# Hybrid attention and mLSTM block with top-4 routed 32-expert feed-forward

A Trainium2 kernel in raw Bass, and a series of changes to it. Each change is traced through the code, then its result is given.

The kernel runs one program per engine and orders the programs with counting semaphores. After the mLSTM and attention heads, a merge and a residual add, 32 experts run as a pipeline: gpsimd gathers and scatters rows, the tensor engine does `gate_up` and `down`, the vector engine does `select`, `rows` and `swiglu`, and the scalar engine does `sigmoid`, `weighted` and `act_rows`. Each stage raises a semaphore whose awaited count is a formula in the turn number. Many steps whose results later work of the same engine uses go through a `Chain`, which adds up at build time how often its semaphore will have been raised. A branch on `flag` repeats the experts over further blocks of 128 slots, each engine that needs one using a separate chain there.

## The inputs

The reference program's inputs, by name, type and shape:

~~~text
x: float32 [1, 512, 1024]
positions: int32 [1, 512]
g_mix: float32 [1, 1024]
w_in: float32 [1, 1024, 10760]
conv_qk: float32 [1, 4, 2048]
b_if: float32 [1, 8]
g_mlstm_norm: float32 [1, 1024]
w_attn_out: float32 [1, 512, 1024]
w_mlstm_out: float32 [1, 1024, 1024]
w_mix_out: float32 [1, 1024, 1024]
g_ffn: float32 [1, 1024]
w_router: float32 [1, 1024, 32]
b_router: float32 [1, 32]
w_gate_up: float32 [1, 32, 1024, 2048]
b_gate_up: float32 [1, 32, 2048]
w_down: float32 [1, 32, 1024, 1024]
b_down: float32 [1, 32, 1024]
g_final: float32 [1024]
~~~

## The kernel

This version passes the check below. Parts that the changes do not touch are left out, as marked.

~~~python
from contextlib import ExitStack
import numpy as np
import concourse.bass as bass
from concourse import mybir
F32 = mybir.dt.float32
BF16 = mybir.dt.bfloat16
I32 = mybir.dt.int32
U32 = mybir.dt.uint32
ALU = mybir.AluOpType
ACT = mybir.ActivationFunctionType
AX = mybir.AxisListType
P = 128
BANK = 512
NEG = -1.0e30
RMS_EPS = 1e-5
LN_EPS = 1e-5
ROPE_THETA = 500000.0
WINDOW0 = 128
SWIGLU_LIMIT = 7.0
SWIGLU_ALPHA = 1.702
TOP_K = 4
ABSENT = 4096
DMA = 16
STOP = 9
class Chain:
    def __init__(self, eng, sem):
        self.eng, self.sem, self.total, self.base, self.n = eng, sem, 0, 0, 0
    def begin(self, turn, per_turn):
        self.total += self.n
        self.per, self.base, self.n = per_turn, self.total + turn * per_turn, 0
    def end(self, turns):
        assert self.n == self.per, f"{self.n} steps in a turn, not {self.per}"
        self.total += turns * self.per
        self.base, self.n = self.total, 0
    def mark(self, ins):
        self.n += 1
        ins.then_inc(self.sem, 1)
    def settle(self):
        self.eng.wait_ge(self.sem, self.base + self.n)
    def step(self, ins):
        self.mark(ins)
        self.settle()
class Region:
    def __init__(self, nc, start, end):
        self.nc, self.at, self.end = nc, start, end
    def tensor(self, name, shape, dt=F32):
        size = 1
        for n in shape[1:]:
            size *= n
        size = -(-size * (2 if dt == BF16 else 4) // 32) * 32
        assert self.at + size <= self.end, f"{name}: {self.at + size} of {self.end}"
        t = self.nc.alloc_sbuf_tensor_at(name, shape, dt, offset=self.at)
        self.at += size
        return t
def hybrid_block(nc, x, positions, g_mix, w_in, conv_qk, b_if, g_mlstm_norm, w_attn_out, w_mlstm_out, w_mix_out,
                 g_ffn, w_router, b_router, w_gate_up, b_gate_up, w_down, b_down, g_final, out):
    _, T, D = x.shape
    NT = T // P
    KD = D // P
    E = w_router.shape[2]
    F = w_down.shape[2]
    F2 = 2 * F
    H = 4
    G = 3
    DH = 128
    MDH = D // H
    QK_SCALE = float(DH) ** -0.5
    MK_SCALE = float(MDH) ** -0.5
    TAPS = conv_qk.shape[1]
    CT = 2 * D // P
    ROT = DH // 4
    HALF = ROT // 2
    AW = G * H * DH
    AQ, AK, AV = 0, AW, 2 * AW
    MQ = 3 * AW
    MK, MV, MO, MI = MQ + D, MQ + 2 * D, MQ + 3 * D, MQ + 4 * D
    MF = MI + H
    GA = MF + H
    GM = GA + D
    assert T == BANK and DH == P and MDH == 2 * P and w_in.shape[2] == GM + D and F == D and E == 32
    def chunked(w):
        return w.rearrange("(k p) n -> p k n", p=P)
# ... lines 83 to 87 left out
    xn_rows = nc.dram_tensor("xn_rows", (T, D), F32).ap()
    y_rows = nc.dram_tensor("y_rows", (T * TOP_K, D), F32).ap()
# ... lines 90 to 107 left out
    GMIX, GFFN, GMEM = TAPS * CT, TAPS * CT + KD, TAPS * CT + 2 * KD
    RING = 12 * F2 * 4
# ... lines 110 to 117 left out
    VN = MDH + 2
    vN = mem.tensor("vN", [P, NT, VN])
    wexp = mem.tensor("wexp", [P, NT, T])
    AT = mem.tensor("AT", [P, NT, T])
# ... lines 122 to 151 left out
    SC = T + 2 * P
# ... lines 153 to 216 left out
    with ctx:
        ps = ctx.enter_context(nc.psum_tensor("ps", [P, 8, BANK], F32))
        def sem(name):
            return ctx.enter_context(nc.semaphore(name))
# ... lines 221 to 237 left out
        rot_ready, av_T, vh_ready, s_mm, smax_ready, exp_ready, pr_ready, pr_T, pT_act, pT_dve, pv_mm, att_ready = (
            sem(n) for n in ("rot_ready", "av_T", "vh_ready", "s_mm", "smax_ready", "exp_ready", "pr_ready", "pr_T", "pT_act",
                             "pT_dve", "pv_mm", "att_ready"))
        sg_ready, merged, mix_mm, h_ready = (sem(n) for n in ("sg_ready", "merged", "mix_mm", "h_ready"))
        h_square, h_var, h_std, hw_ready, hw_used, xn2T_ready, lg_mm, top_ready, gk_ready, memb_ready, pos_mm, tbl_ready = (
            sem(n) for n in ("h_square", "h_var", "h_std", "hw_ready", "hw_used", "xn2T_ready", "lg_mm",
                             "top_ready", "gk_ready", "memb_ready", "pos_mm", "tbl_ready"))
        late_tables, bias_ready, flag_ready, slot_ready = (sem(n) for n in ("late_tables", "bias_ready", "flag_ready", "slot_ready"))
        gu_in = [sem(f"gu_in{s}") for s in range(KD)]
        dn_in = [sem(f"dn_in{s}") for s in range(KD // 2)]
        gu_used, dn_used, te_ready, sel_ready, meta_mm, meta_ready, gathered, xg_T, xT_ready, up_read, gt_ready, sg_ready2, act_ready, act_T, actT_ready, gcur_ready, y_ready, y_stored = (
            sem(n) for n in ("gu_used", "dn_used", "te_ready", "sel_ready", "meta_mm", "meta_ready", "gathered", "xg_T", "xT_ready",
                             "up_read", "gt_ready", "sg_ready2", "act_ready", "act_T", "actT_ready", "gcur_ready", "y_ready", "y_stored"))
        all_stored, gfin_in, f_sum, f_square, f_var, f_std, o_ready, o_stored = (
            sem(n) for n in ("all_stored", "gfin_in", "f_sum", "f_square", "f_var", "f_std", "o_ready", "o_stored"))
        pool_over, dve_over, act_over = sem("pool_over"), sem("dve_over"), sem("act_over")
        y_in = [sem(f"y_in{i}") for i in range(NT)]
        xn_stored = [sem(f"xn_stored{i}") for i in range(NT)]
        TABLES = ("ident", "wif", "ce", "rows", "raw", "vN", "amask", "cmask", "slots", "sel")
        made = {name: n + 1 for n, name in enumerate(TABLES)}
        N_MEM, N_ATT, N_MRG = 8, 3 * G, 8
        ATT0 = N_MEM * H
        MRG0 = ATT0 + N_ATT * H
        MIX0 = MRG0 + N_MRG * (KD // 2)
        def mem_cols(h):
            return [c + MDH * h + P * u for c in (MQ, MK, MV, MO) for u in range(2)]
        def att_cols(h):
            return [c + H * DH * g + DH * h for c in (AQ, AK, AV) for g in range(G)]
        def col(expr):
            return bass.ds(expr, P)
        yfin = guw[:].rearrange("p (i a) n -> p i (a n)", i=NT)
        gfin = dnw[:, 0, :]
        def many(eng):
            eng.wait_ge(flag_ready, 1)
            return eng.value_load(flag[0:1, 0:1], min_val=0, max_val=1)
        def extra(b, e):
            return (b - 1) * E + e
        block = ctx.enter_context(nc.Block())
        @block.sync
        def _(sp):
# ... lines 278 to 284 left out
            nc.sync.dma_start(bcol[32:32 + H, :], b_if[:, H:2 * H].rearrange("a h -> h a")).then_inc(bif_in, DMA)
            sp.wait_ge(tables, made["wif"])
            nc.sync.dma_start(wif[:, :, 0:H], w_in_v[:, :, MI:MI + H]).then_inc(wif_in, DMA)
            nc.sync.dma_start(wif[:, :, 32:32 + H], w_in_v[:, :, MF:MF + H]).then_inc(wif_in, DMA)
# ... lines 289 to 309 left out
            def merge_tiles(b, before):
                at = [P * (2 * b + u) + k0 for u in range(2) for k0 in (GA, GM, 0, 0)]
                if not isinstance(b, int):
                    at = [sp.snap(a) for a in at]
                for u in range(2):
                    for j, w in enumerate((w_in_v, w_in_v, wa_v, wm_v)):
                        s = 4 * u + j
                        if j != 2:
                            sp.wait_ge(w_used, before + s + 1 + (j == 1))
                        nk = w.shape[1]
                        nc.sync.dma_start(wring[:, s, 0:nk * P].rearrange("p (k n) -> p k n", n=P),
                                          w[:, :, col(at[s])]).then_inc(w_in_slot[s], DMA)
            merge_tiles(0, ATT0 + N_ATT * (H - 1))
            with sp.Fori(1, KD // 2) as b:
                merge_tiles(b, MRG0 + N_MRG * (b - 1))
            for k in range(KD):
                sp.wait_ge(w_used, MRG0 + N_MRG * (KD // 2 - 1) + k + 1)
                nc.sync.dma_start(wring[:, k, :], wmix_v[:, k, :]).then_inc(w_in_slot[k], DMA)
            if STOP < 5:
                return
            sp.wait_ge(merged, KD)
            def load_gu(e, s):
                nc.sync.dma_start(guw[:, s, :], gu_v[:, bass.ds(e, 1), s, :].rearrange("p a n -> p (a n)")).then_inc(gu_in[s], DMA)
            def load_dn(e, s):
                nc.sync.dma_start(dnw[:, 2 * s:2 * s + 2, :],
                                  dn_v[:, bass.ds(e, 1), 2 * s:2 * s + 2, :].rearrange("p a k n -> p (a k) n")).then_inc(dn_in[s], DMA)
            def store_normed():
                for i in range(NT):
                    sp.wait_ge(hw_ready, i + 1)
                    nc.sync.dma_start(xn_v[:, i, :], xw[:, i % 2, :]).then_inc(xn_stored[i], DMA)
# ... lines 340 to 378 left out
        def _(pool):
            own = Chain(pool, pool_step)
            g = nc.gpsimd
            def table(name, ins):
                ins.then_inc(tables, 1)
                pool.wait_ge(tables, made[name])
            own.step(g.memset(ident[:], 0.0))
            table("ident", g.affine_select(out=ident[:], in_=ident[:], compare_op=ALU.not_equal, fill=1.0, base=0,
# ... lines 387 to 400 left out
            g.iota(m4[:], pattern=[[-1, P]], base=P, channel_multiplier=1).then_inc(m4_made, 1)
            pool.wait_ge(m4_made, 1)
            own.step(g.memset(bsp[32:64], 0.0))
            pool.wait_ge(brow_in, 6 * DMA)
            hi, lo = slice(64, P), slice(96, P)
            own.step(g.tensor_copy(bsp[0:E], brow[0:E]))
# ... lines 407 to 410 left out
            g.tensor_copy(bsp[lo], brow[lo]).then_inc(bias_ready, 1)
            pool.wait_ge(bias_ready, 1)
            own.step(g.memset(amask[:, :, 0:T + P], 0.0))
            m0, m1, m2 = amask[:, :, 0:T], amask[:, :, T:T + P], amask[:, :, T + P:SC]
# ... lines 415 to 418 left out
            own.step(g.affine_select(out=m1, in_=m1, compare_op=ALU.is_ge, fill=NEG, base=0,
                                     pattern=[[0, NT], [-1, P]], channel_multiplier=1))
            pool.wait_ge(m4_ready, 1)
            table("amask", g.affine_select(out=m2, in_=m2, compare_op=ALU.is_ge, fill=NEG, base=0,
                                  pattern=[[0, NT], [-1, P]], channel_multiplier=1))
# ... lines 424 to 428 left out
            for q in (0, 64):
                own.step(g.affine_select(out=sel[q:q + E], in_=sel[q:q + E], compare_op=ALU.not_equal, fill=1.0, base=0,
                                         pattern=[[-1, E], [0, P]], channel_multiplier=1))
            table("sel", g.affine_select(out=sel[96:P], in_=sel[96:P], compare_op=ALU.not_equal, fill=1.0, base=0,
                                  pattern=[[-1, E], [0, P]], channel_multiplier=1))
            own.settle()
            if STOP < 5:
                return
            pool.wait_ge(mix_mm, 2 * NT)
            own.step(g.memset(xg[:], 0.0))
            own.step(g.iota(iota_e[:], pattern=[[1, E]], base=0, channel_multiplier=0, allow_small_or_imprecise_dtypes=True))
            own.step(g.iota(iota_k[:], pattern=[[1, TOP_K]], base=0, channel_multiplier=0, allow_small_or_imprecise_dtypes=True))
            own.step(g.iota(tokf[:, 0, :], pattern=[[P, NT]], base=-ABSENT, channel_multiplier=1,
                            allow_small_or_imprecise_dtypes=True))
# ... lines 443 to 448 left out
            g.affine_select(out=tri[:], in_=onesb[:], compare_op=ALU.is_gt, fill=0.0, base=0,
                            pattern=[[1, P]], channel_multiplier=-1).then_inc(late_tables, 1)
            pool.wait_ge(tbl_ready, 4)
            for i in range(NT):
                pool.wait_ge(xn_stored[i], DMA)
            def table_of(e, m):
                pool.wait_ge(meta_mm, m)
                g.tensor_copy(te[:], tbl[:, bass.ds(e, 1), :, :].rearrange("p a i v -> p (a i) v")).then_inc(te_ready, 1)
            def gather(e, m, xi):
                pool.wait_ge(meta_ready, 2 * (m + 1))
                pool.wait_ge(gathered, DMA * xi)
                pool.wait_ge(xg_T, 2 * xi)
                own.step(g.tensor_copy(gidx[:], idx_of[:, bass.ds(e, 1), 0]))
                g.tensor_tensor(pool_tick[:], pool_tick[:], pool_tick[:], ALU.mult)
                g.indirect_dma_start(out=xg[:], out_offset=None, in_=xn_rows,
                                     in_offset=bass.IndirectOffsetOnAxis(ap=gidx[:, 0:1], axis=0),
                                     bounds_check=T - 1, oob_is_err=False).then_inc(gathered, DMA)
            def scatter(e, gi):
                pool.wait_ge(y_ready, 2 * (gi + 1))
                pool.wait_ge(y_stored, DMA * gi)
                own.step(g.tensor_copy(sidx[:], idx_of[:, bass.ds(e, 1), 1]))
                g.tensor_tensor(pool_tick[:], pool_tick[:], pool_tick[:], ALU.mult)
                g.indirect_dma_start(out=y_rows, out_offset=bass.IndirectOffsetOnAxis(ap=sidx[:, 0:1], axis=0),
                                     in_=yw[:], in_offset=None,
                                     bounds_check=T * TOP_K - 1, oob_is_err=False).then_inc(y_stored, DMA)
            table_of(0, 0)
            gather(0, 0, 0)
            table_of(1, 1)
            gather(1, 1, 1)
            table_of(2, 2)
            def expert_turn(e):
                gather(e + 1, e + 1, e + 1)
                table_of(e + 2, e + 2)
                scatter(e - 1, e - 1)
            expert_turn(1)
            with pool.Fori(2, E) as e:
                own.begin(e - 2, 2)
                expert_turn(e)
                own.end(E - 2)
            scatter(E - 1, E - 1)
            pool.wait_ge(y_stored, DMA * E)
            with pool.If(many(pool) > 0):
                common, own = own, Chain(pool, pool_over)
                with pool.Fori(1, NT) as b:
                    with pool.Fori(0, E) as e:
                        n = extra(b, e)
                        own.begin(n, 2)
                        table_of(e, E + 2 + n)
                        gather(e, E + 2 + n, E + 1 + n)
                        scatter(e, E + n)
                        pool.wait_ge(y_stored, DMA * (E + 1 + n))
                        own.end((NT - 1) * E)
                own = common
            g.engine_nop().then_inc(all_stored, 1)
        @block.tensor
        def _(pe):
            mm, tr = nc.tensor.matmul, nc.tensor.transpose
            pe.wait_ge(tables, made["ident"])
            pe.wait_ge(vec_in, 4 * DMA)
            tr(ps[:, 7, 0:88], vrow[:, :], ident[0:88, 0:88]).then_inc(vecT_done, 1)
            pe.wait_ge(tables, made["rows"])
            tr(ps[:, 6, 0:1], frow[0:1, 0, :], ident[0:1, 0:1])
            tr(ps[:, 6, 1:2], frow[0:1, 1, :], ident[0:1, 0:1]).then_inc(vecT_done, 1)
            def transpose_rows(ready, used, done, i):
                pe.wait_ge(ready, i + 1)
                for b in range(2):
                    if i >= 2:
                        pe.wait_ge(done, 2 * (i - 2) + b + 1)
                    for k in range(4):
                        last = tr(ps[:, 2 * (i % 2) + b, k * P:(k + 1) * P], xw[:, i % 2, (4 * b + k) * P:(4 * b + k + 1) * P], ident[:])
                    last.then_inc(used, 1)
# ... lines 520 to 526 left out
            def project(slot, uses, bank, rhs=xnT, nk=KD):
                pe.wait_ge(w_in_slot[slot], DMA * uses)
                for k in range(nk):
                    last = mm(ps[:, bank, :], wring[:, slot, k * P:(k + 1) * P], rhs[:, k, :], start=(k == 0), stop=(k == nk - 1))
                last.then_inc(w_used, 1)
            def mem_tile(h, j):
                n = N_MEM * h + j
                if not isinstance(h, int) or n >= 2:
                    pe.wait_ge(proj_out, n - 1)
                project(j, h + 1, j % 2)
            def mem_gates():
                pe.wait_ge(tables, made["ce"])
                pe.wait_ge(gate_rows, 2)
                for i in range(NT):
                    last = tr(ps[:, 5, i * 64:(i + 1) * 64], ce[:, i * P:(i + 1) * P], ident[0:64, 0:64])
                last.then_inc(gate_T, 1)
                for h in range(H):
                    if h >= 2:
                        pe.wait_ge(nmb_ready, h - 1)
                    mm(ps[:, 6 + h % 2, :], head_sel[:, h, :], gat[0:H, 1, :], start=True, stop=True).then_inc(nmb_mm, 1)
# ... lines 547 to 583 left out
            with pe.Fori(1, H) as h:
                for j in range(N_MEM):
                    mem_tile(h, j)
                mem_core(h)
            def att_head(h):
                for j in range(N_ATT):
                    pe.wait_ge(proj_out, ATT0 + N_ATT * h + j - (1 if j else 0))
                    if j < 2:
                        pe.wait_ge(att_ready, NT * h)
                    project(j, h + 1 + (H if j < N_MEM else 0), j % 2)
                for g in range(G):
                    pe.wait_ge(proj_out, ATT0 + N_ATT * h + 2 * G + g + 1)
                    for i in range(NT):
                        src = avraw[:, g, i * P:(i + 1) * P] if g == 0 else avraw[:, g, i:T:NT]
                        last = tr(ps[:, (6, 7, 5)[g], i * P:(i + 1) * P], src, ident[:])
                    last.then_inc(av_T, 1)
                def scores(r):
                    b = 2 + 2 * (r % 2)
                    if r >= 2:
                        pe.wait_ge(smax_ready, NT * h + r - 1)
                    q = lambda g: qk[:, g, r:T:NT]
                    mm(ps[:, b, :], q(0), qk[:, G, :], start=True, stop=True)
                    mm(ps[:, b + 1, 0:P], q(1), qk[:, G + 1, r:T:NT], start=True, stop=True)
                    mm(ps[:, b + 1, P:2 * P], q(2), qk[:, G + 2, r:T:NT], start=True, stop=True).then_inc(s_mm, 1)
                pe.wait_ge(rot_ready, h + 1)
                scores(0)
                pe.wait_ge(vh_ready, G * (h + 1))
                scores(1)
                for r in range(NT):
                    pe.wait_ge(pr_ready, NT * h + r + 1)
                    pe.wait_ge(pT_dve, NT * h + r)
                    pe.wait_ge(pT_act, NT * h + r)
                    for m in range(6):
                        last = tr(ps[:, 6 + m // 4, (m % 4) * P:(m % 4 + 1) * P], pr[:, r % 2, m * P:(m + 1) * P], ident[:])
                        if m == 3:
                            last.then_inc(pr_T, 1)
                    last.then_inc(pr_T, 1)
                    if r + 2 < NT:
                        scores(r + 2)
                    pe.wait_ge(pT_act, NT * h + r + 1)
                    pe.wait_ge(pT_dve, NT * h + r + 1)
                    if r >= 2:
                        pe.wait_ge(att_ready, NT * h + r - 1)
                    for m in range(6):
                        v = vh[:, 0, m, :] if m < NT else vh[:, m - NT + 1, r, :]
                        last = mm(ps[:, r % 2, 0:P], v, pT[:, m, :], start=(m == 0), stop=(m == 5))
                    last.then_inc(pv_mm, 1)
            if STOP >= 3:
                att_head(0)
                with pe.Fori(1, H) as h:
                    att_head(h)
            def merge_step(b):
                for u in range(2):
                    for j, (rhs, nk) in enumerate(((xnT, KD), (xnT, KD), (attT, H), (memT, KD))):
                        if j < 2:
                            pe.wait_ge(sg_ready, 4 * b)
                        else:
                            pe.wait_ge(merged, 2 * b)
                        project(4 * u + j, 2 * H + b + 1, 4 * u + j, rhs, nk)
            if STOP < 4:
                return
            pe.wait_ge(att_ready, NT * H)
            pe.wait_ge(mem_ready, 2 * H)
            merge_step(0)
            with pe.Fori(1, KD // 2) as b:
                merge_step(b)
            pe.wait_ge(merged, KD)
# ... lines 651 to 654 left out
                    for k in range(KD):
                        if i == 0 and n == 0:
                            pe.wait_ge(w_in_slot[k], DMA * (2 * H + KD // 2 + 1))
                        last = mm(ps[:, 4 + 2 * (i % 2) + n, :], mergedT[:, k, i * P:(i + 1) * P], wring[:, k, n * BANK:(n + 1) * BANK],
                                  start=(k == 0), stop=(k == KD - 1))
                    last.then_inc(mix_mm, 1)
            if STOP < 5:
                return
            for i in range(NT):
                transpose_rows(hw_ready, hw_used, xn2T_ready, i)
            pe.wait_ge(router_in, 2 * DMA)
            for i in range(NT):
                pe.wait_ge(xn2T_ready, 2 * (i + 1))
                if i == 0:
# ... lines 669 to 682 left out
            def slots_of(m):
                pe.wait_ge(sel_ready, NT * (m + 1))
                for i in range(NT):
                    last = mm(ps[:, TB1, 0:4], sels[:, i, :], te[:, i, :], start=(i == 0), stop=(i == NT - 1))
                last.then_inc(meta_mm, 1)
            def rows_T(m, xi):
                pe.wait_ge(gathered, DMA * (xi + 1))
                for b, bank in enumerate((TB0, TB1)):
                    if b == 1:
                        pe.wait_ge(meta_ready, 2 * (m + 1))
                    for k in range(4):
                        last = tr(ps[:, bank, k * P:(k + 1) * P], xg[:, (4 * b + k) * P:(4 * b + k + 1) * P], ident[:])
                    last.then_inc(xg_T, 1)
            def gate_up(e, xi, gi):
                pe.wait_ge(xT_ready, 2 * (xi + 1))
                pe.wait_ge(up_read, gi)
                for n in range(4):
                    mm(ps[:, GUB + n, :], sel[:, bass.ds(e, 1), :].rearrange("p a s -> p (a s)"), bsp[:, n * BANK:(n + 1) * BANK],
                       start=True, stop=False)
                for k in range(KD):
                    pe.wait_ge(gu_in[k], DMA * (gi + 1))
                    for n in range(4):
                        last = mm(ps[:, GUB + n, :], xT[:, k, :], guw[:, k, n * BANK:(n + 1) * BANK], start=False, stop=(k == KD - 1))
                    last.then_inc(gu_used, 1)
            def down(e, gi):
                pe.wait_ge(actT_ready, 2 * (gi + 1))
                pe.wait_ge(y_ready, 2 * gi)
                for n in range(2):
                    mm(ps[:, DNB + n, :], sel[:, bass.ds(e, 1), :].rearrange("p a s -> p (a s)"),
                       bsp[:, F2 + n * BANK:F2 + (n + 1) * BANK], start=True, stop=False)
                for k in range(KD):
                    if k % 2 == 0:
                        pe.wait_ge(dn_in[k // 2], DMA * (gi + 1))
                    for n in range(2):
                        last = mm(ps[:, DNB + n, :], actT[:, k, :], dnw[:, k, n * BANK:(n + 1) * BANK], start=False, stop=(k == KD - 1))
                    if k % 2:
                        last.then_inc(dn_used, 1)
            def act_rows_T(gi, xi):
                pe.wait_ge(act_ready, gi + 1)
                pe.wait_ge(xT_ready, 2 * (xi + 1))
                for b, bank in enumerate((TB0, TB1)):
                    for k in range(4):
                        last = tr(ps[:, bank, k * P:(k + 1) * P], act[:, (4 * b + k) * P:(4 * b + k + 1) * P], ident[:])
                    last.then_inc(act_T, 1)
# ... lines 727 to 730 left out
            slots_of(1)
            gate_up(0, 0, 0)
            pe.wait_ge(meta_ready, 4)
            slots_of(2)
            rows_T(2, 1)
            act_rows_T(0, 1)
            def expert_turn(e):
                gate_up(e, e, e)
                pe.wait_ge(actT_ready, 2 * e)
                slots_of(e + 2)
                rows_T(e + 2, e + 1)
                down(e - 1, e - 1)
                act_rows_T(e, e + 1)
            expert_turn(1)
            with pe.Fori(2, E) as e:
                expert_turn(e)
            down(E - 1, E - 1)
            with pe.If(many(pe) > 0):
                with pe.Fori(1, NT) as b:
                    with pe.Fori(0, E) as e:
                        n = extra(b, e)
                        slots_of(E + 2 + n)
# ... lines 753 to 757 left out
        def _(sc):
            own = Chain(sc, act_step)
            a = nc.scalar.activation
            def squares(i, ready, count, n, done):
                sc.wait_ge(ready, count)
                a(ps[:, 0:2, :].rearrange("p b n -> p (b n)"), hres[:, i, :], ACT.Square, accum_out=ssq[:, n, i:i + 1]).then_inc(done, 1)
            def std(n, ready, done):
                sc.wait_ge(ready, 1)
                a(ssq[:, n, :], ssq[:, n, :], ACT.Sqrt).then_inc(done, 1)
# ... lines 767 to 815 left out
            with sc.Fori(1, H) as h:
                mem_head(h)
            def att_head(h):
                for j in range(2 * G):
                    sc.wait_ge(w_used, ATT0 + N_ATT * h + j + 1)
                    nc.scalar.copy(qk[:, j, :], ps[:, j % 2, :]).then_inc(proj_out, 1)
                for g in range(G):
                    sc.wait_ge(w_used, ATT0 + N_ATT * h + 2 * G + g + 1)
                    nc.scalar.copy(avraw[:, g, :], ps[:, g % 2, :]).then_inc(proj_out, 1)
                for g in range(G):
                    sc.wait_ge(av_T, G * h + g + 1)
                    nc.scalar.copy(vh[:, g, :, :].rearrange("p i c -> p (i c)"), ps[:, (6, 7, 5)[g], :]).then_inc(vh_ready, 1)
                def weights(r):
                    sc.wait_ge(smax_ready, NT * h + r + 1)
                    a(pr[:, r % 2, :], sm[:, r % 2, :], ACT.Exp, bias=smax[:, r % 2, 1:2], scale=QK_SCALE,
                      accum_out=smax[:, r % 2, 2:3]).then_inc(exp_ready, 1)
                weights(0)
                for r in range(NT):
                    if r + 1 < NT:
                        weights(r + 1)
                    sc.wait_ge(pr_T, 2 * (NT * h + r) + 1)
                    nc.scalar.copy(pT[:, 0:4, :].rearrange("p m c -> p (m c)"), ps[:, 6, :]).then_inc(pT_act, 1)
            if STOP >= 3:
                att_head(0)
                with sc.Fori(1, H) as h:
                    att_head(h)
            if STOP < 4:
                return
            def merge_step(b):
                for u in range(2):
                    for j in range(2):
                        sc.wait_ge(w_used, MRG0 + N_MRG * b + 4 * u + j + 1)
                        sc.wait_ge(merged, 2 * b)
                        a(sgm[:, u, j, :], ps[:, 4 * u + j, :], ACT.Sigmoid).then_inc(sg_ready, 1)
            sc.wait_ge(att_ready, NT * H)
            merge_step(0)
            with sc.Fori(1, KD // 2) as b:
                merge_step(b)
            if STOP < 5:
                return
            for i in range(NT):
                if i:
                    sc.wait_ge(h_square, i)
                squares(i, h_ready, 2 * (i + 1), 1, h_square)
            std(1, h_var, h_std)
            sc.wait_ge(top_ready, 1)
            a(gk[:], gk[:], ACT.Exp).then_inc(gk_ready, 1)
            def sigmoid(gi):
                sc.wait_ge(gt_ready, gi + 1)
                a(sg[:], gt[:], ACT.Sigmoid, scale=SWIGLU_ALPHA).then_inc(sg_ready2, 1)
            def weighted(e, gi):
                sc.wait_ge(y_ready, 2 * gi)
                own.step(nc.scalar.copy(gcur[:], gate_of[:, bass.ds(e, 1)]))
                sc.wait_ge(dn_used, (KD // 2) * (gi + 1))
                sc.wait_ge(y_stored, DMA * gi)
                for n in range(2):
                    nc.scalar.mul(yw[:, n * BANK:(n + 1) * BANK], ps[:, 4 + n, :], gcur[:, 0:1]).then_inc(y_ready, 1)
            def act_rows(gi):
                for b, bank in enumerate((7, 6)):
                    sc.wait_ge(act_T, 2 * gi + b + 1)
                    nc.scalar.copy(actT[:, 4 * b:4 * b + 4, :].rearrange("p k c -> p (k c)"), ps[:, bank, :]).then_inc(actT_ready, 1)
            sigmoid(0)
            act_rows(0)
            def expert_turn(e):
                sigmoid(e)
                weighted(e - 1, e - 1)
                act_rows(e)
            expert_turn(1)
            with sc.Fori(2, E) as e:
                own.begin(e - 2, 1)
                expert_turn(e)
                own.end(E - 2)
            weighted(E - 1, E - 1)
            with sc.If(many(sc) > 0):
                common, own = own, Chain(sc, act_over)
                with sc.Fori(1, NT) as b:
                    with sc.Fori(0, E) as e:
                        n = extra(b, e)
                        own.begin(n, 1)
                        sigmoid(E + n)
                        act_rows(E + n)
                        weighted(e, E + n)
                        own.end((NT - 1) * E)
                own = common
            for i in range(NT):
                if i:
                    sc.wait_ge(f_square, i)
                squares(i, f_sum, i + 1, 2, f_square)
            std(2, f_var, f_std)
        @block.vector
        def _(dve):
            own = Chain(dve, dve_step)
            v = nc.vector
            tt, ts, stt = v.tensor_tensor, v.tensor_scalar, v.scalar_tensor_tensor
            def variance(n, ready, done):
                dve.wait_ge(ready, NT)
                ts(ssq[:, n, :], ssq[:, n, :], 1.0 / D, RMS_EPS, ALU.mult, ALU.add).then_inc(done, 1)
            def scaled_chunks(count, gain, ready, at):
                for b in range(2):
                    dve.wait_ge(count[0], count[1] + b + 1)
                    bank, dst = at(b)
                    tt(dst, ps[:, bank, :].rearrange("p (k c) -> p k c", k=4),
                       vecT[:, gain + 4 * b:gain + 4 * b + 4].unsqueeze(2).to_broadcast([P, 4, P]), ALU.mult).then_inc(ready, 1)
# ... lines 919 to 934 left out
            TWO_PI = 2.0 * float(np.pi)
# ... lines 936 to 938 left out
            MAGIC = 1.5 * 2 ** 23
            TOP = 3.1415925
# ... lines 941 to 953 left out
            R = slice(0, H)
# ... lines 955 to 962 left out
            own.step(v.tensor_tensor_scan(gat[R, 2, :], ones_row[:], gat[R, 1, :], 0.0, ALU.mult, ALU.add))
            dve.wait_ge(tables, made["ce"])
            own.step(tt(ce[R, :], gat[R, 0, :], gat[R, 2, :], ALU.subtract))
            own.step(v.tensor_tensor_scan(gat[R, 0, :], ones_row[:], ce[R, :], 0.0, ALU.mult, ALU.max))
# ... lines 967 to 971 left out
            own.step(ts(m4[:], m4[:], 3, None, ALU.bitwise_and))
            ts(amask[:, :, T + P:SC], m4[:].unsqueeze(1).to_broadcast([P, NT, P]), NEG, None, ALU.mult).then_inc(m4_ready, 1)
            WEXPS = 2 * NT - 1
            def mem_head(h, first=False):
# ... lines 976 to 992 left out
                if first:
# ... lines 994 to 996 left out
                    dve.wait_ge(nmb_ready, H)
                    dve.wait_ge(tables, made["cmask"])
                v.tensor_copy(ch[:], ceT[:, :, bass.ds(h, 1)].rearrange("p i a -> p (i a)")).then_inc(cols_ready, 1)
                v.tensor_copy(eh[:], expE[:, :, bass.ds(h, 1)].rearrange("p i a -> p (i a)")).then_inc(cols_ready, 1)
# ... lines 1001 to 1032 left out
            mem_head(0, first=True)
            own.end(1)
            with dve.Fori(1, H) as h:
                own.begin(h - 1, 36)
                mem_head(h)
                own.end(H - 1)
            def att_head(h):
                dve.wait_ge(proj_out, ATT0 + N_ATT * h + 2 * G)
                swap = [(i + HALF) % ROT for i in range(ROT)]
                rows = qk[0:ROT, :, :]
                flat = lambda t: t.rearrange("p g t -> p (g t)")
                v.memset(tick[:], 0.0)
                own.step(v.stream_shuffle(flat(rs[:]), flat(rows), swap))
                own.mark(tt(rs[:], rs[:], rsin[:].unsqueeze(1).to_broadcast([ROT, 2 * G, T]), ALU.mult))
                own.step(tt(rows, rows, rcos[:].unsqueeze(1).to_broadcast([ROT, 2 * G, T]), ALU.mult))
                tt(rows, rows, rs[:], ALU.add).then_inc(rot_ready, 1)
                def masked(r):
                    dve.wait_ge(s_mm, NT * h + r + 1)
                    b = 2 + 2 * (r % 2)
                    v.memset(tick[:], 0.0)
                    own.step(v.tensor_tensor_reduce(out=sm[:, r % 2, :], in0=ps[:, b:b + 2, :].rearrange("p b t -> p (b t)")[:, 0:SC],
                                                    in1=amask[:, r, :], scale=1.0, scalar=NEG, op0=ALU.add, op1=ALU.max,
                                                    accum_out=smax[:, r % 2, 0:1]))
                    ts(smax[:, r % 2, 1:2], smax[:, r % 2, 0:1], -QK_SCALE, None, ALU.mult).then_inc(smax_ready, 1)
                def weights(r):
                    dve.wait_ge(exp_ready, NT * h + r + 1)
                    own.step(v.reciprocal(smax[:, r % 2, 3:4], smax[:, r % 2, 2:3]))
                    ts(pr[:, r % 2, :], pr[:, r % 2, :], smax[:, r % 2, 3:4], None, ALU.mult).then_inc(pr_ready, 1)
                masked(0)
                masked(1)
                weights(0)
                for r in range(NT):
                    if r + 2 < NT:
                        masked(r + 2)
                    dve.wait_ge(pr_T, 2 * (NT * h + r + 1))
                    v.tensor_copy(pT[:, 4:6, :].rearrange("p m c -> p (m c)"), ps[:, 7, 0:2 * P]).then_inc(pT_dve, 1)
                    if r + 1 < NT:
                        weights(r + 1)
                    dve.wait_ge(pv_mm, NT * h + r + 1)
                    v.tensor_copy(attT[:, bass.ds(h, 1), r:T:NT].rearrange("p a t -> p (a t)"), ps[:, r % 2, 0:P]).then_inc(att_ready, 1)
            if STOP >= 3:
                dve.wait_ge(tables, made["amask"])
                own.begin(0, 11)
                att_head(0)
                own.end(1)
                with dve.Fori(1, H) as h:
                    own.begin(h - 1, 11)
                    att_head(h)
                    own.end(H - 1)
            if STOP < 4:
                return
            def merge_step(b):
                for u in range(2):
                    for j in range(2):
                        dve.wait_ge(w_used, MRG0 + N_MRG * b + 4 * u + 2 + j + 1)
                        dve.wait_ge(sg_ready, 4 * b + 2 * u + j + 1)
                        own.mark(tt(mgt[:, u, j, :], ps[:, 4 * u + 2 + j, :], sgm[:, u, j, :], ALU.mult))
                    own.settle()
                    tt(mergedT[:, bass.ds(2 * b + u, 1), :].rearrange("p a t -> p (a t)"), mgt[:, u, 0, :], mgt[:, u, 1, :],
                       ALU.add).then_inc(merged, 1)
            own.begin(0, 4)
            merge_step(0)
            own.end(1)
            with dve.Fori(1, KD // 2) as b:
                own.begin(b - 1, 4)
                merge_step(b)
                own.end(KD // 2 - 1)
            for i in range(NT):
                for n in range(2):
                    dve.wait_ge(mix_mm, 2 * i + n + 1)
                    hn = hres[:, i, n * BANK:(n + 1) * BANK]
                    tt(hn, hn, ps[:, 4 + 2 * (i % 2) + n, :], ALU.add).then_inc(h_ready, 1)
            if STOP < 5:
                return
            variance(1, h_square, h_var)
            dve.wait_ge(h_std, 1)
            own.step(v.reciprocal(rstd[:, 1, :], ssq[:, 1, :]))
            for i in range(NT):
                if i >= 2:
                    dve.wait_ge(hw_used, 2 * (i - 1))
# ... lines 1113 to 1155 left out
            def select(m, slots):
                dve.wait_ge(te_ready, m + 1)
                dve.wait_ge(meta_mm, m)
                for i in range(NT):
                    ts(sels[:, i, :], slots[:], te[:, i, 0:1], None, ALU.is_equal).then_inc(sel_ready, 1)
            def selected(e, m):
                dve.wait_ge(meta_mm, m + 1)
                ts(idx_of[:, bass.ds(e, 1), :].rearrange("p a c -> p (a c)"), ps[:, 6, 1:3], float(ABSENT), None, ALU.add).then_inc(meta_ready, 1)
                v.tensor_copy(gate_of[:, bass.ds(e, 1)], ps[:, 6, 3:4]).then_inc(meta_ready, 1)
            def rows(xi):
                scaled_chunks((xg_T, 2 * xi), GFFN, xT_ready, lambda b: ((7, 6)[b], xT[:, 4 * b:4 * b + 4, :]))
            def swiglu(gi):
                dve.wait_ge(gu_used, KD * (gi + 1))
                hg = ps[:, 0:4, :].rearrange("p b (n c) -> p c (b n)", c=2)
                ts(gt[:], hg[:, 0, :], SWIGLU_LIMIT, None, ALU.min).then_inc(gt_ready, 1)
                ts(up[:], hg[:, 1, :], SWIGLU_LIMIT, -SWIGLU_LIMIT, ALU.min, ALU.max).then_inc(up_read, 1)
                dve.wait_ge(sg_ready2, gi + 1)
                own.step(tt(gt[:], gt[:], sg[:], ALU.mult))
                dve.wait_ge(act_T, 2 * gi)
                stt(act[:], up[:], 1.0, gt[:], ALU.add, ALU.mult).then_inc(act_ready, 1)
            own.begin(0, 1)
# ... lines 1177 to 1184 left out
            swiglu(0)
            own.end(1)
            with dve.Fori(1, E) as e:
                own.begin(e - 1, 1)
                select(e + 2, iota_slot)
                selected(e + 2, e + 2)
                rows(e + 1)
                swiglu(e)
                own.end(E - 1)
            with dve.If(many(dve) > 0):
                common, own = own, Chain(dve, dve_over)
                v.tensor_copy(slot_b[:], iota_slot[:]).then_inc(slot_ready, 1)
                with dve.Fori(1, NT) as b:
                    dve.wait_ge(slot_ready, b)
                    ts(slot_b[:], slot_b[:], float(P), None, ALU.add).then_inc(slot_ready, 1)
                    dve.wait_ge(slot_ready, b + 1)
                    v.memset(tick[:], 0.0)
                    with dve.Fori(0, E) as e:
                        n = extra(b, e)
                        own.begin(n, 1)
                        select(E + 2 + n, slot_b)
                        selected(e, E + 2 + n)
                        rows(E + 1 + n)
                        swiglu(E + n)
                        own.end((NT - 1) * E)
                own = common
            for i in range(NT):
                dve.wait_ge(y_in[i], DMA)
                y = yfin[:, i, :]
                own.mark(tt(y[:, 0:D], y[:, 0:D], y[:, D:2 * D], ALU.add))
                own.step(tt(y[:, 2 * D:3 * D], y[:, 2 * D:3 * D], y[:, 3 * D:4 * D], ALU.add))
                own.mark(tt(hres[:, i, :], hres[:, i, :], y[:, 0:D], ALU.add))
# ... lines 1217 to 1224 left out
_INS = ['x', 'positions', 'g_mix', 'w_in', 'conv_qk', 'b_if', 'g_mlstm_norm', 'w_attn_out', 'w_mlstm_out', 'w_mix_out', 'g_ffn',
        'w_router', 'b_router', 'w_gate_up', 'b_gate_up', 'w_down', 'b_down', 'g_final']
def kernel(**inputs):
# ... lines 1228 to 1231 left out
    for name in _INS:
        a = np.ascontiguousarray(inputs[name])
        arrays[f"in_{name}"] = a
        args.append(nc.dram_tensor(f"in_{name}", a.shape, mybir.dt.from_np(a.dtype), kind="ExternalInput").ap())
    shape = arrays["in_x"].shape
    args.append(nc.dram_tensor("out_0", shape, F32, kind="ExternalOutput").ap())
# ... lines 1238 to 1241 left out
~~~

## The check

Each version is built for the chip and then run in the instruction-level simulator with its race detector on. The run must end, and the outputs must be finite and agree with the reference within bounds. A version can fail by a data race (a PSUM bank conflict among them), a semaphore race, a deadlock, NaN or inf, wrong values, a read of memory that it has not written, or a refusal by the build. The simulator fills memory that was never written with NaN and refuses most reads of bytes that still belong to an earlier tile.

## Change 1, to the kernel above

~~~diff
--- before.py
+++ after.py
@@ -734,16 +734,13 @@
             slots_of(2)
             rows_T(2, 1)
             act_rows_T(0, 1)
-            def expert_turn(e):
+            with pe.Fori(1, E) as e:
                 gate_up(e, e, e)
                 pe.wait_ge(actT_ready, 2 * e)
                 slots_of(e + 2)
                 rows_T(e + 2, e + 1)
                 down(e - 1, e - 1)
                 act_rows_T(e, e + 1)
-            expert_turn(1)
-            with pe.Fori(2, E) as e:
-                expert_turn(e)
             down(E - 1, E - 1)
             with pe.If(many(pe) > 0):
                 with pe.Fori(1, NT) as b:
~~~

The change replaces the tensor engine's separate `expert_turn(1)` and its loop from 2 with one `pe.Fori(1, E)` loop holding the same calls. Two things are to be checked: whether every wait count and `bass.ds` index in `gate_up`, `rows_T`, `down` and `act_rows_T` is right when `e` is a loop register equal to 1, and whether the single loop issues each expert's turn exactly once.

Every count in the turn is a formula in `e`, and the Python tests inside the helpers look only at `k`, `b` and `i`. At `e` = 1, `gate_up` awaits `xT_ready` 4, `up_read` 1 and each `gu_in[k]` 32, and indexes `sel` at 1. `rows_T` gets (3, 2) and awaits `gathered` 48, completed by gpsimd's `gather(2, 2, 2)`, and `meta_ready` 8, completed by the vector turn's `selected(3, 3)`. `down` gets (0, 0): it awaits `actT_ready` 2 from `act_rows(0)`, `y_ready` 0 and `dn_in[k // 2]` 16, and indexes `sel` at 0. `act_rows_T` awaits `act_ready` 2 from `swiglu(1)` and `xT_ready` 6 from `rows(2)`. No `Chain` appears in this program's turn, so no build-time total depends on where the loop begins.

`pe.Fori(1, E)` with `E` 32 makes 31 trips, 1 to 31, the same as one turn plus a loop of 30. With `gate_up(0, 0, 0)` ahead, `gu_used` ends at 8 * 32 = 256, the count `swiglu(31)` awaits. With `down(E - 1, E - 1)` behind, `dn_used` ends at 128, the count `weighted(31, 31)` awaits. `act_T` ends at 64 for `act_rows(31)`.

Verdict: it passes the check.

Result: the version passed the check.

## Change 2, on top of change 1

~~~diff
--- before.py
+++ after.py
@@ -250,7 +250,6 @@
                              "up_read", "gt_ready", "sg_ready2", "act_ready", "act_T", "actT_ready", "gcur_ready", "y_ready", "y_stored"))
         all_stored, gfin_in, f_sum, f_square, f_var, f_std, o_ready, o_stored = (
             sem(n) for n in ("all_stored", "gfin_in", "f_sum", "f_square", "f_var", "f_std", "o_ready", "o_stored"))
-        pool_over, dve_over, act_over = sem("pool_over"), sem("dve_over"), sem("act_over")
         y_in = [sem(f"y_in{i}") for i in range(NT)]
         xn_stored = [sem(f"xn_stored{i}") for i in range(NT)]
         TABLES = ("ident", "wif", "ce", "rows", "raw", "vN", "amask", "cmask", "slots", "sel")
@@ -476,19 +475,15 @@
             table_of(1, 1)
             gather(1, 1, 1)
             table_of(2, 2)
-            def expert_turn(e):
+            with pool.Fori(1, E) as e:
+                own.begin(e - 1, 2)
                 gather(e + 1, e + 1, e + 1)
                 table_of(e + 2, e + 2)
                 scatter(e - 1, e - 1)
-            expert_turn(1)
-            with pool.Fori(2, E) as e:
-                own.begin(e - 2, 2)
-                expert_turn(e)
-                own.end(E - 2)
+                own.end(E - 1)
             scatter(E - 1, E - 1)
             pool.wait_ge(y_stored, DMA * E)
             with pool.If(many(pool) > 0):
-                common, own = own, Chain(pool, pool_over)
                 with pool.Fori(1, NT) as b:
                     with pool.Fori(0, E) as e:
                         n = extra(b, e)
@@ -498,7 +493,6 @@
                         scatter(e, E + n)
                         pool.wait_ge(y_stored, DMA * (E + 1 + n))
                         own.end((NT - 1) * E)
-                own = common
             g.engine_nop().then_inc(all_stored, 1)
         @block.tensor
         def _(pe):
@@ -861,7 +855,6 @@
                 sc.wait_ge(gt_ready, gi + 1)
                 a(sg[:], gt[:], ACT.Sigmoid, scale=SWIGLU_ALPHA).then_inc(sg_ready2, 1)
             def weighted(e, gi):
-                sc.wait_ge(y_ready, 2 * gi)
                 own.step(nc.scalar.copy(gcur[:], gate_of[:, bass.ds(e, 1)]))
                 sc.wait_ge(dn_used, (KD // 2) * (gi + 1))
                 sc.wait_ge(y_stored, DMA * gi)
@@ -873,18 +866,14 @@
                     nc.scalar.copy(actT[:, 4 * b:4 * b + 4, :].rearrange("p k c -> p (k c)"), ps[:, bank, :]).then_inc(actT_ready, 1)
             sigmoid(0)
             act_rows(0)
-            def expert_turn(e):
+            with sc.Fori(1, E) as e:
+                own.begin(e - 1, 1)
                 sigmoid(e)
                 weighted(e - 1, e - 1)
                 act_rows(e)
-            expert_turn(1)
-            with sc.Fori(2, E) as e:
-                own.begin(e - 2, 1)
-                expert_turn(e)
-                own.end(E - 2)
+                own.end(E - 1)
             weighted(E - 1, E - 1)
             with sc.If(many(sc) > 0):
-                common, own = own, Chain(sc, act_over)
                 with sc.Fori(1, NT) as b:
                     with sc.Fori(0, E) as e:
                         n = extra(b, e)
@@ -893,7 +882,6 @@
                         act_rows(E + n)
                         weighted(e, E + n)
                         own.end((NT - 1) * E)
-                own = common
             for i in range(NT):
                 if i:
                     sc.wait_ge(f_square, i)
@@ -1189,7 +1177,6 @@
                 swiglu(e)
                 own.end(E - 1)
             with dve.If(many(dve) > 0):
-                common, own = own, Chain(dve, dve_over)
                 v.tensor_copy(slot_b[:], iota_slot[:]).then_inc(slot_ready, 1)
                 with dve.Fori(1, NT) as b:
                     dve.wait_ge(slot_ready, b)
@@ -1204,7 +1191,6 @@
                         rows(E + 1 + n)
                         swiglu(E + n)
                         own.end((NT - 1) * E)
-                own = common
             for i in range(NT):
                 dve.wait_ge(y_in[i], DMA)
                 y = yfin[:, i, :]
~~~

The change folds the gpsimd and scalar expert loops, drops the `pool_over`, `dve_over` and `act_over` chains in favour of the common ones, and removes the `y_ready` wait from `weighted`. Two things are to be checked: whether each write of `gcur` is ordered after the earlier `nc.scalar.mul` reads of it, and whether `dve_step` reaches the counts awaited after `dve.If` on either path.

`weighted` writes `gcur` in `own.step`, whose wait comes after that copy and before the reads; two `nc.scalar.mul` then read `gcur` and raise `y_ready`. In loop turn `e` a detour still covers the reads of turn `e - 1`: gpsimd's `scatter(e - 2, e - 2)` awaits `y_ready` 2 * (e - 1), its next `table_of(e + 2, e + 2)` raises `te_ready`, `select(e + 2, iota_slot)` awaits that before `swiglu(e)` raises `gt_ready`, and `sigmoid(e)` awaits `gt_ready`.

After the loop, `weighted(E - 1, E - 1)` has no `sigmoid` in front. The reads of `weighted(30, 30)` raise `y_ready` to 62, and the only waits between them and the next copy are `act_T` 63 and 64. Behind those, `down(30, 30)` awaited only 60, and `scatter(30, 30)`, which awaits 62, follows the gather they need. FIFO issue is no completion wait, so the copy into `gcur` is unordered against those reads.

On `dve_step`, `own.end((NT - 1) * E)` adds 96 at build time. The taken branch raises them; with `flag` 0 the closing `own.step` asks 96 too many. That stall lies past the vector expert loop, and nothing ahead of the `gcur` write awaits it, so the race is met first.

Verdict: it fails with a data race.

Result: the version failed with a data race.

~~~text
RaceCondition: Single-core race (core 0)
WRITE(gcur_133) without proper synchronization with prior op READ(gcur_133) which is Activation instruction #379, but this WRITE is only synchronized with Activation instructions through #377.
Prior Instruction I-3062 : ACT Activation out=[dt.float32@yw_127_set+512:[[1024, 128], [1, 512]]] in=[dt.float32@ps_set+2560:[[4096, 128], [1, 512]], 0, dt.float32@gcur_133_set:[[1, 128], [1, 1]], 0] func=ActivationFunctionType.Identity  update:S[y_ready]++1
Current Instruction I-3075 : ACT TensorCopy out=[dt.float32@gcur_133_set:[[1, 128], [1, 1]]] in=[dt.float32@gate_of_131_set+31:[[34, 128], [1, 1]]]  update:S[act_step]++1
~~~

## Change 3, on top of change 1

~~~diff
--- before.py
+++ after.py
@@ -476,15 +476,12 @@
             table_of(1, 1)
             gather(1, 1, 1)
             table_of(2, 2)
-            def expert_turn(e):
+            with pool.Fori(1, E) as e:
+                own.begin(e - 1, 2)
                 gather(e + 1, e + 1, e + 1)
                 table_of(e + 2, e + 2)
                 scatter(e - 1, e - 1)
-            expert_turn(1)
-            with pool.Fori(2, E) as e:
-                own.begin(e - 2, 2)
-                expert_turn(e)
-                own.end(E - 2)
+                own.end(E - 1)
             scatter(E - 1, E - 1)
             pool.wait_ge(y_stored, DMA * E)
             with pool.If(many(pool) > 0):
@@ -873,15 +870,12 @@
                     nc.scalar.copy(actT[:, 4 * b:4 * b + 4, :].rearrange("p k c -> p (k c)"), ps[:, bank, :]).then_inc(actT_ready, 1)
             sigmoid(0)
             act_rows(0)
-            def expert_turn(e):
+            with sc.Fori(1, E) as e:
+                own.begin(e - 1, 1)
                 sigmoid(e)
                 weighted(e - 1, e - 1)
                 act_rows(e)
-            expert_turn(1)
-            with sc.Fori(2, E) as e:
-                own.begin(e - 2, 1)
-                expert_turn(e)
-                own.end(E - 2)
+                own.end(E - 1)
             weighted(E - 1, E - 1)
             with sc.If(many(sc) > 0):
                 common, own = own, Chain(sc, act_over)
@@ -893,7 +887,6 @@
                         act_rows(E + n)
                         weighted(e, E + n)
                         own.end((NT - 1) * E)
-                own = common
             for i in range(NT):
                 if i:
                     sc.wait_ge(f_square, i)
@@ -1038,7 +1031,6 @@
                 swap = [(i + HALF) % ROT for i in range(ROT)]
                 rows = qk[0:ROT, :, :]
                 flat = lambda t: t.rearrange("p g t -> p (g t)")
-                v.memset(tick[:], 0.0)
                 own.step(v.stream_shuffle(flat(rs[:]), flat(rows), swap))
                 own.mark(tt(rs[:], rs[:], rsin[:].unsqueeze(1).to_broadcast([ROT, 2 * G, T]), ALU.mult))
                 own.step(tt(rows, rows, rcos[:].unsqueeze(1).to_broadcast([ROT, 2 * G, T]), ALU.mult))
@@ -1046,7 +1038,6 @@
                 def masked(r):
                     dve.wait_ge(s_mm, NT * h + r + 1)
                     b = 2 + 2 * (r % 2)
-                    v.memset(tick[:], 0.0)
                     own.step(v.tensor_tensor_reduce(out=sm[:, r % 2, :], in0=ps[:, b:b + 2, :].rearrange("p b t -> p (b t)")[:, 0:SC],
                                                     in1=amask[:, r, :], scale=1.0, scalar=NEG, op0=ALU.add, op1=ALU.max,
                                                     accum_out=smax[:, r % 2, 0:1]))
~~~

The change folds the gpsimd and scalar expert loops, drops the scalar engine's `own = common`, and removes the `tick` memsets from the vector engine's `att_head` and `masked`. Two things are to be checked: whether `stream_shuffle` and `tensor_tensor_reduce` may directly follow the waits on `proj_out` and `s_mm`, and whether `pool_step` and `act_step` reach every count that `own` awaits.

The wait on `proj_out` at `ATT0 + N_ATT * h + 2 * G` covers the scalar engine's six copies into `qk`, each raising it by one, and `stream_shuffle` reads only `qk`. Its output `rs` was last read by the previous head's add, which raised `rot_ready`; the tensor engine awaited that before `scores(0)` and `s_mm`, which `masked(0)` awaited. `s_mm` sits on the third matmul of `scores(r)`, and the Trainium skill's TensorE page says matmuls complete in program order, so all 768 score columns are written before `tensor_tensor_reduce`. The removed memsets raised nothing, and no printed line reads `tick`; the head keeps 3 + 4 + 4 = 11 steps.

On gpsimd, `gather` and `scatter` step once each: `own.begin(e - 1, 2)` places turn `e` at 2 * (e - 1) past the total before the loop, `own.end(E - 1)` adds 62, and `scatter(E - 1, E - 1)` awaits the 63rd. On scalar, 31 turns give 31 steps and `weighted(E - 1, E - 1)` awaits the 32nd of `act_step`, counted in the same way.

After the scalar branch `own` stays on `act_over`. The lines that follow wait on `f_sum`, `f_square` and `f_var`, directly or inside `squares` and `std`, and never touch `own`.

Verdict: it passes the check.

Result: the version passed the check.
